# A change to a kernel

A Trainium2 kernel in raw Bass. Each change is traced through the code before it is run; then its result is given, and at the end why.

## The inputs

From the reference program:

~~~python
D_MODEL = 1024
BATCH = 1
SEQ = 512
DEPTH = 1
CONV_WIDTH = D_MODEL // 2
CONV_KERNEL = 31
N_HEADS = 8
HEAD_DIM = 64
ATT_WIDTH = N_HEADS * HEAD_DIM
N_BRANCH = 2
D_FF = -(-8 * D_MODEL // (3 * 256)) * 256
IN_COLS = 2 * CONV_WIDTH + 3 * ATT_WIDTH + N_BRANCH * D_MODEL
Q_BLOCK = 128
EPS = 1e-6
FOX_HEADS = 8
FOX_WIDTH = FOX_HEADS * HEAD_DIM
DIFF_HEADS = 4
DIFF_QK_DIM = 64
DIFF_V_DIM = 2 * DIFF_QK_DIM
DIFF_WIDTH = DIFF_HEADS * DIFF_V_DIM
MIX_WIDTH = FOX_WIDTH + DIFF_WIDTH
D_FF_2 = ((8 * D_MODEL + 767) // 768) * 256
BLOCK_Q = 128
NEG_INF = -1e30
SPLIT_SIZES = (
    FOX_WIDTH,
    FOX_WIDTH,
    FOX_WIDTH,
    FOX_HEADS,
    2 * DIFF_HEADS * DIFF_QK_DIM,
    2 * DIFF_HEADS * DIFF_QK_DIM,
    DIFF_WIDTH,
)
IN_WIDTH = sum(SPLIT_SIZES)
_drawn_inputs = setup_inputs
def setup_inputs(seed=0):
    out = dict(first_inputs(seed))
    for name, value in second_inputs(seed + 1).items():
        if name != "x":
            out[name + "_2"] = value
    return out
def setup_inputs(seed=0):
    import zlib
    import numpy as np
    out = dict(_drawn_inputs(seed))
    spreads = {}
    factors = {'pre_mix_g': 4.247,
     'post_mix_g': 4.002,
     'pre_ffn_g': 4.256,
     'post_ffn_g': 5.415,
     'conv_b': 4.513,
     'conv_ln_g': 7.31,
     'conv_ln_b': 7.859,
     'mix_norm_g_2': 4.346,
     'lambda_q1_2': 200.0,
     'lambda_k1_2': 4.554,
     'lambda_q2_2': 84.72,
     'lambda_k2_2': 23.272,
     'diff_norm_g_2': 24.225,
     'ffn_norm_g_2': 5.349,
     'final_norm_g_2': 23.182}
    for name, (base, spread) in spreads.items():
        noise = np.random.default_rng([zlib.crc32(name.encode()), seed]).standard_normal(out[name].shape)
        drawn = base * np.exp(spread * noise) if base else spread * noise
        out[name] = __import__('jax').numpy.asarray(drawn.astype(out[name].dtype))
    for name, factor in factors.items():
        out[name] = (out[name] * factor).astype(out[name].dtype)
    return out
~~~

## The kernel

This version passes the check below. Parts that the changes do not touch are left out, as marked.

~~~python
from contextlib import ExitStack
import concourse.bass as bass
from concourse import mybir
P = 128
D = 1024
SEQ = 512
KT = D // P
NB = SEQ // P
HEADS = 8
HD = 64
CT = 512 // P
TAPS = 31
PAD = TAPS - 1
FT = 2816 // P
DH = 4
# ... lines 16 to 27 left out
PLAIN = 3
BY_SEVEN = FT - PLAIN
HALF = KT // 2
TOK = SEQ // 2
# ... lines 32 to 83 left out
def build(nc, t):
    f32, f32r, bf16, i32 = mybir.dt.float32, mybir.dt.float32r, mybir.dt.bfloat16, mybir.dt.int32
    ACT, ALU, AX = mybir.ActivationFunctionType, mybir.AluOpType, mybir.AxisListType
    ctx = ExitStack()
    with ctx:
        top = [(nc.sbuf_base + 63) // 64 * 64]
        def place(name, shape, dt, at=None):
            size = 2 if dt == bf16 else 4
            for s in shape[1:]:
                size *= s
            if at is None:
                at = top[0]
                top[0] += (size + 63) // 64 * 64
            assert at + size <= 229376, name
            return nc.alloc_sbuf_tensor_at(name, shape, dt, offset=at)
        K = 1024
# ... lines 100 to 102 left out
        h_at = top[0]
# ... lines 104 to 131 left out
        t_buf = [place(f"t_buf{i}", [P, SEQ], f32) for i in range(2)]
# ... lines 133 to 138 left out
        A0 = top[0]
# ... lines 140 to 160 left out
        h_f = place("h_f", [P, KT, SEQ], f32, at=A0 + 28 * K)
        quads = [place(f"quads{i}", [P, 7 * SEQ], f32, at=A0 + 48 * K + 14 * K * ((i + BY_SEVEN) % 2))
                 for i in range(2)]
        S_AT = {"s1": 76, "s2": 84, "s4": 92}
        s_hi = {n: place(f"{n}_hi", [P, HALF, TOK], f32r, at=A0 + at * K) for n, at in S_AT.items()}
        s_lo = {n: place(f"{n}_lo", [P, HALF, TOK], f32r, at=A0 + (at + 4) * K) for n, at in S_AT.items()}
        s_f = {n: place(f"{n}_f", [P, HALF, TOK], f32, at=A0 + (at + 4) * K) for n, at in S_AT.items()}
        s_f["s3"] = place("s3_f", [P, HALF, TOK], f32, at=A0 + 24 * K)
        s_hi["s3"], s_lo["s3"] = h_hi[:, 0:HALF, TOK:SEQ], h_lo[:, 0:HALF, TOK:SEQ]
        S_ORDER = ("s1", "s2", "s4", "s3")
# ... lines 171 to 182 left out
        pt_hi = place("pt_hi", [P, WIDE], f32r, at=A0 + 80 * K)
        pt_lo = place("pt_lo", [P, WIDE], f32r, at=A0 + 85 * K)
        sel = place("sel", [P, HEADS, P], f32r, at=A0 + 90 * K)
        fc_hl = place("fc_hl", [P, SEQ], f32r, at=A0 + 94 * K)
# ... lines 187 to 195 stand in the diff
        raw_full = [sem(f"raw_full{i}") for i in range(RAW)]
        ada_in = [sem(f"ada_in{k}") for k in range(KT)]
        x_tile = [sem(f"x_tile{k}") for k in range(KT)]
        raw_used, hi_ready, panel_used, ada_dots_done = (sem("raw_used"), sem("hi_ready"), sem("panel_used"),
                                                         sem("ada_dots_done"))
        cols_in, c_in, x_again, lam_in, out_done = (sem("cols_in"), sem("c_in"), sem("x_again"),
                                                          sem("lam_in"), sem("out_done"))
        c_act, consts, consts2, tri_ready, sel_ready = (sem("c_act"), sem("consts"), sem("consts2"),
                                                        sem("tri_ready"), sem("sel_ready"))
# ... lines 205 to 207 left out
        t_ready, th_ready, h_ready, yt_ready, x_ready = (sem("t_ready"), sem("th_ready"), sem("h_ready"),
                                                         sem("yt_ready"), sem("x_ready"))
        x_even = sem("x_even")
# ... lines 211 to 213 left out
        hi_of = {n: sem(f"hi_of_{n}") for n in ("qk1", "v1", "qk2", "v2", "v3", "qk3")}
        lo_of = {n: sem(f"lo_of_{n}") for n in ("qk1", "v1", "qk2", "v2", "v3", "qk3")}
        v_done = {n: sem(f"v_done_{n}") for n in ("v1", "v2", "v3")}
# ... lines 217 to 219 left out
        x_add = {n: sem(f"x_add_{n}") for n in ("wout_a", "wout_b", "ffn_out2")}
        out_done_of = {n: sem(f"out_done_{n}") for n in ("ffn_out1", "ffn_out2", "wout_a", "wout_b")}
        silu_of, prod_of, act_hi_of, act_lo_of = (
            {n: sem(f"{what}_{n}") for n in ("ffn_in1", "ffn_in2")} for what in ("silu", "prod", "act_hi", "act_lo"))
        quad_in = [sem(f"quad_in{i}") for i in range(2)]
        hf_ready, s_made, s_hi_of, s_lo_of, t_made, unit_lo = (sem("hf_ready"), sem("s_made"), sem("s_hi_of"),
# ... lines 226 to 243 left out
        flog_b, flog_ln, fc_ready = sem("flog_b"), sem("flog_ln"), sem("fc_ready")
# ... lines 245 to 252 left out
        QK2_AT = [0, 1, 3, 4, 5, 6, 7, 8]
        K3_AT = [8, 9, 10, 11, 4, 5, 6, 7]
        QK1_BANK = [0, 1, 2, 3, 4, 5, 6, 7]
        V1_BANK = [3, 4, 5, 6]
        GATE_BANK = [7] * 9 + [0, 1, 2, 7, 0, 1, 2]
# ... lines 258 to 264 stand in the diff
        MS_BANK = {1: 7, 2: 5, 3: 6, 4: 0, 5: 1, 6: 6, 7: 0}
        CV_MEAN, CV_VAR = 3, 4
        ROOT_2, ODD_2 = 2, 4
        BY_KEY = [(0, 0, 512), (1, 512, 896), (2, 896, 1280)]
# ... lines 269 to 278 left out
        def out_last(name, m):
            if m % 4 == 3:
                return panel_used, FIRST[name] + (FT * m + FT - 1) // 8 + 1
# ... lines 282 to 286 left out
        def unit_count(s, j, part):
            return 4 * BY_SEVEN * s + UNIT_N[j, part] + 1
# ... lines 289 to 302 left out
        def _(sp):
# ... lines 304 to 311 left out
            def pair_in(s, j):
                if j >= 2:
                    sp.wait_ge(unit_lo, unit_count(s, j - 2, 2))
                elif s == 1:
                    sp.wait_ge(po_done, HEADS + DH)
# ... lines 317 to 340 left out
        def _(pool):
# ... lines 342 to 363 left out
            nc.gpsimd.tensor_scalar(mod_b[:], col("ada_b", KT, KT), 1.0, None, ALU.add).then_inc(mod_one, 1)
            pool.wait_ge(mod_one, 1)
            for k in range(KT):
                pool.wait_ge(ada_dots_done, 2 * k + 2)
                nc.gpsimd.tensor_scalar(gain[:, 0, k:k + 1], mod[:, KT + k:KT + k + 1], mod_b[:, k:k + 1],
                                        col("pre_mix_g", k), ALU.add, ALU.mult).then_inc(mod_ready, 1)
                nc.gpsimd.tensor_scalar(mod[:, k:k + 1], mod[:, k:k + 1], col("ada_b", k), None, ALU.add)\
                    .then_inc(mod_ready, 1)
            for n, (c, j) in enumerate(SUM_ORDER):
                pool.wait_ge(tap_prod, n + 3)
# ... lines 374 to 395 stand in the diff
            for at in (0, HD):
                nc.gpsimd.iota(pos_i[at:at + 1, :], pattern=[[1, SEQ]], base=0, channel_multiplier=0)\
                    .then_inc(consts2, 1)
            pool.wait_ge(consts2, 4)
            for n, off in enumerate((0, 32, 64, 96)):
                nc.gpsimd.affine_select(out=sel_f[:], in_=sel_f[:], compare_op=ALU.not_equal, fill=-1.0, base=-off,
                                        pattern=[[-1, HEADS], [0, P]], channel_multiplier=1).then_inc(consts2, 1)
                pool.wait_ge(consts2, 5 + n)
            nc.gpsimd.tensor_copy(sel[:], sel_f[:]).then_inc(sel_ready, 1)
            nc.gpsimd.tensor_copy(pos_f[:], pos_i[:]).then_inc(sel_ready, 1)
            pool.wait_ge(sel_ready, 2)
            nc.gpsimd.tensor_copy(pos[:], pos_f[:]).then_inc(sel_ready, 1)
# ... lines 408 to 414 stand in the diff
            def link(ins):
                seq[0] += 1
                ins.then_inc(act_seq, 1)
                act.wait_ge(act_seq, seq[0])
            def tables(n):
                nc.scalar.add_instruction(mybir.InstLoadActFuncSet(name=f"I-{nc.next_id()}", act_func_set_id=n))
            def prepare(name, i):
                while prepared[0] <= min(FIRST[name] + i + AHEAD, N_PANELS - 1):
                    p = prepared[0]
                    if p in UNIT:
                        src, w, made = unit_part(p)
                        act.wait_ge(t_made, made)
                    else:
                        src, w = raw[AT[p] % RAW][:], PANEL
                        act.wait_ge(raw_full[AT[p] % RAW], 16 * (AT[p] // RAW + 1))
                    if SLOT_FREE[p]:
                        act.wait_ge(panel_used, SLOT_FREE[p])
                    nc.scalar.activation(w_hi[SLOT[p]][:, 0:w], src, ACT.Copy).then_inc(hi_ready, 1)
                    prepared[0] += 1
# ... lines 434 to 448 left out
            def h_halves(n, shift_of=None, keep=False, between=None):
                for k in range(KT):
# ... lines 451 to 454 left out
                    else:
                        nc.scalar.activation(h_hi[:, k, :], t_buf[k % 2][:], ACT.Copy).then_inc(th_ready, 1)
                    if keep and shift_of:
                        nc.scalar.activation(h_f[:, k, :], t_buf[k % 2][:], ACT.Identity, bias=shift_of(k))\
                            .then_inc(hf_ready, 1)
                    elif keep:
                        nc.scalar.activation(h_f[:, k, :], t_buf[k % 2][:], ACT.Copy).then_inc(hf_ready, 1)
# ... lines 462 to 490 left out
            for c in range(CT):
# ... lines 492 to 494 left out
                nc.scalar.activation(t_buf[c % 2][:], ps[:, 2 * c + 1, :], ACT.Sigmoid).then_inc(glu_sig, 1)
# ... lines 496 to 592 left out
            for m in range(KT):
                prepare("merge", m + 1)
                act.wait_ge(mg_sum, m + 1)
                nc.scalar.activation(h_hi[:, m, :], t_buf[m % 2][:], ACT.Copy).then_inc(mg_hi, 1)
            act.wait_ge(mg_c, KT)
            nc.scalar.dma_start(x[:], t["x"]).then_inc(x_again, 16)
# ... lines 599 to 610 left out
            for k in range(KT):
                act.wait_ge(*(x_ready, k // 2 + 1) if k % 2 else (x_even, k // 2 + 1))
# ... lines 613 to 615 left out
            def ffn_in(s):
                name, seven = ("ffn_in1", "ffn_in2")[s], SEVENS[s]
                pairs0, units0 = BY_SEVEN * s, 4 * BY_SEVEN * s
                def split(i):
                    act.wait_ge(prod_of[name], i + 1)
                    nc.scalar.activation(act_hi[:, i, :], act_f[:, i, :], ACT.Copy).then_inc(act_hi_of[name], 1)
                def sum_hi(n):
                    act.wait_ge(s_made, 4 * s + n + 1)
                    nc.scalar.activation(s_hi[S_ORDER[n]][:], s_f[S_ORDER[n]][:], ACT.Copy).then_inc(s_hi_of, 1)
                for i in range(PLAIN):
# ... lines 626 to 629 left out
                    nc.scalar.activation(t_buf[i % 2][:], ps[:, 2 * i, :], ACT.Silu).then_inc(silu_of[name], 1)
# ... lines 631 to 636 left out
                def copy_out(to, bank):
                    nc.scalar.activation(to, ps[:, bank, 0:TOK], ACT.Copy).then_inc(part_out, 1)
# ... lines 639 to 648 left out
                act.wait_ge(s_made, 4 * s + 4)
                nc.scalar.activation(s_hi["s3"], s_f["s3"][:], ACT.Copy).then_inc(s_hi_of, 1)
                for j in range(BY_SEVEN):
# ... lines 652 to 682 left out
                    nc.scalar.activation(t_buf[j % 2][:, 0:TOK], t_buf[j % 2][:, 0:TOK], ACT.Silu).then_inc(part_silu, 1)
# ... lines 684 to 686 left out
                act.wait_ge(unit_lo, unit_count(s, BY_SEVEN - 1, 3))
# ... lines 688 to 703 left out
            for k in range(KT):
                act.wait_ge(x_ready, KT // 2 + k + 1)
# ... lines 706 to 708 left out
                if k == 3:
                    prepare("qk2", UNSCALED - 1 - AHEAD)
            prepare("qk2", UNSCALED - AHEAD)
            root(5)
            h_halves(2, between=lambda k: prepare("qk2", UNSCALED + 1 - AHEAD) if k == 0 else None)
            def u_tile(n):
                act.wait_ge(t_ready, 3 * KT + n + 1)
                nc.scalar.activation(m_hi[:, QK[n], :], u_out[n % 2][:], ACT.Copy).then_inc(hi_of["qk2"], 1)
            def flog_parts():
                act.wait_ge(flog_b, 2)
                link(nc.scalar.activation(t_buf[0][:], fc_f[:], ACT.Abs))
                prepare("qk2", UNSCALED + 1)
                link(nc.scalar.activation(t_buf[0][:], t_buf[0][:], ACT.Exp, scale=-1.0))
                nc.scalar.activation(t_buf[0][:], t_buf[0][:], ACT.Ln, bias=1.0).then_inc(flog_ln, 1)
            prepare("qk2", UNSCALED)
# ... lines 724 to 730 stand in the diff
                    j = QK2_AT.index(i)
                    qk_tile("qk2", i, QK2_BANK[i], QK[j], j % 2, m_hi)
            act.wait_ge(lam_dot, 2)
            nc.scalar.activation(lam_s[:, 2:4], lam_s[:, 0:2], ACT.Exp).then_inc(lam_exp, 1)
# ... lines 735 to 760 left out
            v_tiles("v2", v2_hi, V2_BANK)
# ... lines 762 to 783 left out
            def square_head(h):
                act.wait_ge(dn_clamp, h + 1)
                nc.scalar.activation(sq[h % 2][:], t_buf[h % 2][:], ACT.Square).then_inc(dn_sq, 1)
# ... lines 787 to 814 left out
            for m in range(KT):
                if m % 2 == 0:
                    prepare("wout_b", m // 2)
                act.wait_ge(x_add["wout_b"], m + 1)
# ... lines 819 to 830 left out
        def _(dve):
# ... lines 832 to 836 left out
            def feed(name, i, dots=False):
                last = min(FIRST[name] + i + AHEAD, N_PANELS - 1)
                upto = ORDER_AT[last + 1] - 1 if dots else ORDER_AT[last]
                while taken[0] <= upto:
                    kind, q = ORDER[taken[0]]
                    what, j = ITEMS[q] if kind == "item" else (kind, 0)
                    if what == "unit":
                        src, w, _ = unit_part(q)
                        dve.wait_ge(hi_ready, q + 1)
                        nc.vector.tensor_tensor(w_lo[SLOT[q]][:, 0:w], src, w_hi[SLOT[q]][:, 0:w].bitcast(f32),
                                                ALU.subtract).then_inc(unit_lo, 1)
                    elif what == "ada":
                        dve.wait_ge(raw_full[q % RAW], 16 * (q // RAW + 1))
                        nc.vector.scalar_tensor_tensor(out=raw[q % RAW][:], in0=raw[q % RAW][:], scalar=1.0,
                                                       in1=c_all[:], op0=ALU.mult, op1=ALU.mult,
                                                       accum_out=mod[:, j:j + 1]).then_inc(raw_used, 1)
                    else:
                        p = FIRST[what] + j
                        dve.wait_ge(hi_ready, p + 1)
                        nc.vector.tensor_tensor(w_lo[SLOT[p]][:], raw[q % RAW][:], w_hi[SLOT[p]][:].bitcast(f32),
                                                ALU.subtract).then_inc(raw_used, 1)
                    taken[0] += 1
            def first_sums(s, j):
                n = 4 * BY_SEVEN * s + 4 * j
                dve.wait_ge(quad_in[j % 2], 32 * (s * ((BY_SEVEN + 1 - j % 2) // 2) + j // 2 + 1))
                nc.vector.tensor_tensor(quad(j, 1), quad(j, 5), quad(j, 2), ALU.subtract).then_inc(t_made, 1)
                dve.wait_ge(t_made, n + 1)
                nc.vector.tensor_tensor(quad(j, 4), quad(j, 6), quad(j, 1), ALU.subtract).then_inc(t_made, 1)
            def second_sums(s, j):
                n = 4 * BY_SEVEN * s + 4 * j
                nc.vector.tensor_tensor(quad(j, 5), quad(j, 6), quad(j, 5), ALU.subtract).then_inc(t_made, 1)
                dve.wait_ge(t_made, n + 2)
                nc.vector.tensor_tensor(quad(j, 0), quad(j, 3), quad(j, 4), ALU.subtract).then_inc(t_made, 1)
            def normalise(n, n_root, gain_of, shift_of=None, kept=None, between=None):
                def lo(k):
                    dve.wait_ge(th_ready, H_AT[n] + k + 1)
                    if shift_of:
                        nc.vector.scalar_tensor_tensor(out=h_lo[:, k, :], in0=t_buf[k % 2][:], scalar=shift_of(k),
                                                       in1=h_hi[:, k, :].bitcast(f32), op0=ALU.add,
                                                       op1=ALU.subtract).then_inc(h_ready, 1)
                    else:
                        nc.vector.tensor_tensor(h_lo[:, k, :], t_buf[k % 2][:], h_hi[:, k, :].bitcast(f32),
                                                ALU.subtract).then_inc(h_ready, 1)
                dve.wait_ge(rstd_ready, n_root)
                for k in range(KT):
                    if k >= 2:
                        dve.wait_ge(h_ready, H_AT[n] + k - 1)
                    if k >= 2 and kept is not None:
                        dve.wait_ge(hf_ready, KT * kept + k - 1)
# ... lines 886 to 892 left out
            def add_unscaled():
                def add(k):
                    dve.wait_ge(yt_ready, KT + k + 1)
                    nc.vector.tensor_tensor(x[:, k, :], x[:, k, :], t_buf[k % 2][:], ALU.add).then_inc(x_ready, 1)
                def scaled(k):
                    if k >= 2:
                        dve.wait_ge(x_ready, KT // 2 + k - 1)
                    nc.vector.scalar_tensor_tensor(out=t_buf[k % 2][:], in0=y_ffn[:, k, :], scalar=gain[:, 3, k:k + 1],
                                                   in1=rstd[:], op0=ALU.mult, op1=ALU.mult).then_inc(yt_ready, 1)
# ... lines 902 to 918 left out
            def add_normed_2():
                def scaled(k):
                    if k >= 4 and k % 2 == 0:
                        dve.wait_ge(x_even, k // 2 - 1)
                    if k >= 3 and k % 2:
                        dve.wait_ge(x_ready, k // 2)
                    nc.vector.scalar_tensor_tensor(out=ps[:, ODD_2, :] if k % 2 else t_buf[k // 2 % 2][:],
                                                   in0=y_mix[:, k, :], scalar=gain[:, 1, k:k + 1],
                                                   in1=ps[:, ROOT_2, :], op0=ALU.mult, op1=ALU.mult)\
                        .then_inc(yt_ready, 1)
# ... lines 929 to 931 left out
                for k in range(1, KT, 2):
                    if k + 1 < KT:
                        scaled(k + 1)
                    dve.wait_ge(yt_ready, k + 1)
                    nc.vector.tensor_tensor(x[:, k, :], x[:, k, :], ps[:, ODD_2, :], ALU.add).then_inc(x_ready, 1)
                    if k + 2 < KT:
                        scaled(k + 2)
            def add_square(n, opens=False):
# ... lines 940 to 944 left out
                else:
                    nc.vector.tensor_tensor(acc[:], acc[:], sq[n % 2][:], ALU.add).then_inc(sq_used, 1)
# ... lines 947 to 959 left out
            def qk_lo_tile(name, i, bank, to, j, hi, lo, n):
                dve.wait_ge(hi_of[name], n)
                nc.vector.scalar_tensor_tensor(out=lo[:, to, :], in0=ps[:, bank, :], scalar=qk_scale[:, j:j + 1],
                                               in1=hi[:, to, :].bitcast(f32), op0=ALU.mult, op1=ALU.subtract)\
                    .then_inc(lo_of[name], 1)
            def v_tiles(name, hi, lo, banks):
                for tt in range(NB):
                    dve.wait_ge(hi_of[name], tt + 1)
                    nc.vector.tensor_tensor(lo[:, tt, :], ps[:, banks[tt], :], hi[:, tt, :].bitcast(f32),
                                            ALU.subtract).then_inc(lo_of[name], 1)
# ... lines 970 to 981 left out
            def first_lo(k):
                dve.wait_ge(th_ready, k + 1)
                nc.vector.scalar_tensor_tensor(out=h_lo[:, k, :], in0=t_buf[k % 2][:], scalar=mod[:, k:k + 1],
                                               in1=h_hi[:, k, :].bitcast(f32), op0=ALU.add,
                                               op1=ALU.subtract).then_inc(h_ready, 1)
# ... lines 987 to 1011 left out
            def softplus(h):
                zb = 3 * (h % 2)
                dve.wait_ge(z_exp, h + 1)
                for c, lo, up in BY_KEY:
                    nc.vector.scalar_tensor_tensor(out=sb_e[:, lo:up], in0=ps[:, zb + c, 0:up - lo], scalar=0.0,
                                                   in1=sb_e[:, lo:up], op0=ALU.max, op1=ALU.add).then_inc(sp_part, 1)
# ... lines 1018 to 1021 left out
                nc.vector.tensor_tensor(sb_lo[:], sb_e[:], sb_hi[:].bitcast(f32), ALU.subtract).then_inc(sp_ready, 1)
            def head_lo(h, hi, lo, ready, out):
                rows = slice(HD * (h % 2), HD * (h % 2) + HD)
                dve.wait_ge(ready, h + 1)
                nc.vector.tensor_tensor(lo[rows, h // 2, :], ps[rows, 6, :], hi[rows, h // 2, :].bitcast(f32),
                                        ALU.subtract).then_inc(out, 1)
# ... lines 1028 to 1035 left out
            for h in range(HEADS):
# ... lines 1037 to 1042 left out
                nc.vector.tensor_tensor(a_lo[:], sb_a[:], a_hi[:].bitcast(f32), ALU.subtract).then_inc(a_ready, 1)
# ... lines 1044 to 1047 left out
            for i in range(KT + 1, 2 * KT):
# ... lines 1049 to 1051 left out
                if i == 11:
                    dve.wait_ge(cv_mean, 1)
                    for c in range(CT):
                        nc.vector.scalar_tensor_tensor(out=conv[:, c, :], in0=ps[:, CV_MEAN, :],
                                                       scalar=-float(D // 512), in1=conv[:, c, :], op0=ALU.mult,
                                                       op1=ALU.add).then_inc(cv_sub, 1)
                if i == 13:
# ... lines 1059 to 1063 left out
                    for c in range(CT):
                        dve.wait_ge(cv_hi_s, c + 1)
                        nc.vector.tensor_tensor(cv_lo[:, c, :], conv[:, c, :], cv_hi[:, c, :].bitcast(f32),
                                                ALU.subtract).then_inc(cv_ready, 1)
            dve.wait_ge(gate_sig, 2)
            def merge_lo(m):
                dve.wait_ge(mg_hi, m + 1)
                nc.vector.tensor_tensor(h_lo[:, m, :], t_buf[m % 2][:], h_hi[:, m, :].bitcast(f32), ALU.subtract)\
                    .then_inc(mg_lo, 1)
            feed("merge", 0)
            for m in range(KT):
# ... lines 1075 to 1080 left out
                nc.vector.tensor_tensor(t_buf[m % 2][:], ps[:, bank_c, :], gate_c[:, m, :], ALU.mult)\
# ... lines 1082 to 1084 left out
                nc.vector.tensor_tensor(t_buf[m % 2][:], t_buf[m % 2][:], sq[m % 2][:], ALU.add).then_inc(mg_sum, 1)
                if m < KT - 1:
                    feed("merge", m + 1)
                merge_lo(m)
            feed("wo", 0, dots=True)
            link(nc.vector.memset(acc[:], 0.0))
# ... lines 1091 to 1099 stand in the diff
            link(nc.vector.scalar_tensor_tensor(out=gain[:, 2, :], in0=mod[:, 32:40], scalar=1.0,
                                                in1=col("pre_ffn_g", 0, KT), op0=ALU.add, op1=ALU.mult))
            dve.wait_ge(y_out["wo"], KT)
            dve.wait_ge(x_again, 16)
            add_normed_2()
            normalise(1, 3, lambda k: gain[:, 2, k:k + 1], lambda k: mod[:, 24 + k:25 + k], kept=0)
            def ffn_in(s):
                name, seven = ("ffn_in1", "ffn_in2")[s], SEVENS[s]
                pairs0 = BY_SEVEN * s
                up = acc
                def split_lo(i):
                    dve.wait_ge(act_hi_of[name], i + 1)
                    nc.vector.tensor_tensor(act_lo[:, i, :], act_f[:, i, :], act_hi[:, i, :].bitcast(f32),
                                            ALU.subtract).then_inc(act_lo_of[name], 1)
                def sum_lo(n):
                    dve.wait_ge(s_made, 4 * s + min(n + 2, 4))
                    dve.wait_ge(s_hi_of, 4 * s + n + 1)
# ... lines 1117 to 1124 stand in the diff
                    dve.wait_ge(panel_used, FIRST[name] + 2 * i + 2)
                    dve.wait_ge(silu_of[name], i + 1)
                    nc.vector.tensor_tensor(act_f[:, i, :], ps[:, 2 * i + 1, :], t_buf[i % 2][:], ALU.mult)\
                        .then_inc(prod_of[name], 1)
# ... lines 1129 to 1133 left out
                def second_tokens(j):
                    dve.wait_ge(part_out, 4 * (pairs0 + j) + U3_OUT)
                    nc.vector.tensor_tensor(up[:, TOK:SEQ], sq[1][:, 0:TOK], sq[1][:, TOK:SEQ], ALU.add)\
                        .then_inc(part_sum, 1)
                def product(j):
                    dve.wait_ge(part_silu, 2 * (pairs0 + j) + SILU_C21)
                    dve.wait_ge(part_sum, 3 * (pairs0 + j) + C22)
                    nc.vector.tensor_tensor(act_f[:, PLAIN + j, :], up[:], t_buf[j % 2][:], ALU.mult)\
                        .then_inc(prod_of[name], 1)
                dve.wait_ge(s_hi_of, 4 * s + 4)
                nc.vector.tensor_tensor(s_lo["s3"], s_f["s3"][:], s_hi["s3"].bitcast(f32), ALU.subtract)\
                    .then_inc(s_lo_of, 1)
# ... lines 1146 to 1152 stand in the diff
                    if more:
                        first_sums(s, j + 1)
                    if j:
                        feed(seven, UNIT_N[j - 1, 3])
                    if more:
                        second_sums(s, j + 1)
# ... lines 1159 to 1166 left out
                    dve.wait_ge(prod_of[name], PLAIN + max(j - 1, 0))
                    nc.vector.tensor_tensor(t_buf[j % 2][:, 0:TOK], ps[:, bank_c, 0:TOK], sq[0][:, 0:TOK], ALU.add)\
# ... lines 1169 to 1172 left out
                    dve.wait_ge(prod_of[name], PLAIN + j)
                    nc.vector.tensor_tensor(up[:, 0:TOK], ps[:, bank_b, 0:TOK], sq[0][:, TOK:SEQ], ALU.add)\
# ... lines 1175 to 1179 left out
                second_tokens(BY_SEVEN - 1)
# ... lines 1181 to 1183 left out
                product(BY_SEVEN - 1)
                dve.wait_ge(prod_of[name], FT)
                link(nc.vector.memset(acc[:], 0.0))
                feed(out, 2 - AHEAD)
                for n in range(11, FT):
                    split_lo(n)
            ffn_in(0)
            for m in range(KT):
                for i in range(22 * m // 8, 22 * (m + 1) // 8):
                    feed("ffn_out1", i)
                if m == KT - 1:
                    feed("qk2", UNSCALED - 2 - AHEAD)
                add_square(3 * KT + m)
            dve.wait_ge(raw_used, AT[FIRST["ffn_out1"] + 11])
            link(nc.vector.tensor_tensor(mod[:, 40:48], mod[:, 40:48], col("ada_b", 40, KT), ALU.add))
            link(nc.vector.tensor_tensor(gain[:, 3, :], mod[:, 40:48], col("post_ffn_g", 0, KT), ALU.mult))
# ... lines 1200 to 1205 stand in the diff
                dve.wait_ge(panel_used, FIRST["qk2"] + 3)
                nc.vector.tensor_tensor(sq[1][:], ps[:, QK2_BANK[2], :], rstd[:], ALU.mult).then_inc(flog_b, 1)
                dve.wait_ge(flog_b, 1)
                nc.vector.tensor_scalar(fc_f[:], sq[1][:], col("b_forget_2"), None, ALU.add).then_inc(flog_b, 1)
                dve.wait_ge(flog_b, 2)
                link(nc.vector.tensor_scalar(t_buf[1][:], fc_f[:], 0.0, None, ALU.min))
                feed("qk2", UNSCALED + 1)
# ... lines 1213 to 1215 left out
                link(nc.vector.tensor_tensor_scan(acc[:], t_buf[1][:], t_buf[0][:], 0.0, ALU.add, ALU.subtract))
                link(nc.vector.tensor_copy(fc_hl[0:32, :], acc[0:32, :]))
                link(nc.vector.tensor_tensor(sq[0][0:32, :], acc[0:32, :], fc_hl[0:32, :].bitcast(f32), ALU.subtract))
# ... lines 1219 to 1221 left out
            def u_tile(n):
                i = U_TILES[n]
                dve.wait_ge(panel_used, FIRST["qk2"] + UNSCALED)
                if n >= 2:
                    dve.wait_ge(lo_of["qk2"], QK2_OUT.index(U_TILES[n - 2]) + 1)
                nc.vector.scalar_tensor_tensor(out=u_out[n % 2][:], in0=ps[:, QK2_BANK[i], :],
                                               scalar=qk_scale[:, n % 2:n % 2 + 1], in1=rstd[:], op0=ALU.mult,
                                               op1=ALU.mult).then_inc(t_ready, 1)
            def u_tile_lo(n):
                dve.wait_ge(hi_of["qk2"], QK2_OUT.index(U_TILES[n]) + 1)
                nc.vector.tensor_tensor(m_lo[:, QK[n], :], u_out[n % 2][:], m_hi[:, QK[n], :].bitcast(f32),
                                        ALU.subtract).then_inc(lo_of["qk2"], 1)
            feed("qk2", UNSCALED)
            flog_sums()
            u_tile_lo(0)
# ... lines 1237 to 1243 stand in the diff
                elif n >= 2:
                    j = QK2_AT.index(i)
                    qk_lo_tile("qk2", i, QK2_BANK[i], QK[j], j % 2, m_hi, m_lo, n + 1)
            dve.wait_ge(lam_in, 16)
# ... lines 1248 to 1252 left out
            link(nc.vector.tensor_tensor(lam_s[:, 4:5], lam_s[:, 3:4], lam_s[:, 2:3], ALU.subtract))
            link(nc.vector.tensor_scalar(lam_s[:, 5:6], lam_s[:, 4:5], -LAM_INIT, None, ALU.add))
# ... lines 1255 to 1306 left out
            v_tiles("v2", v2_hi, v2_lo, V2_BANK)
# ... lines 1308 to 1336 left out
            def mean_head(h):
# ... lines 1338 to 1343 left out
                nc.vector.scalar_tensor_tensor(out=rstd[:], in0=mean, scalar=EPS, in1=down[:],
                                               op0=ALU.add, op1=ALU.mult).then_inc(dn_eps, 1)
# ... lines 1346 to 1349 left out
            def lo_head(h):
                dve.wait_ge(dn_hi, h + 1)
                nc.vector.scalar_tensor_tensor(out=m_lo[:, 8 + h, :], in0=o_diff[:, h, :], scalar=lam_s[:, 6:7],
                                               in1=m_hi[:, 8 + h, :].bitcast(f32), op0=ALU.mult,
                                               op1=ALU.subtract).then_inc(dn_ready, 1)
            def fox_part(m):
                dve.wait_ge(*half_last("wout_a", m))
                nc.vector.tensor_tensor(x[:, m, :], x[:, m, :], ps[:, 7, :], ALU.add).then_inc(x_add["wout_a"], 1)
# ... lines 1358 to 1364 left out
            for h in range(DH):
# ... lines 1366 to 1373 left out
                if h + 1 < DH:
# ... lines 1375 to 1381 left out
                    lo_head(h - 1)
            mean_head(DH - 1)
            normalise_head(DH - 1)
            lo_head(DH - 1)
# ... lines 1386 to 1403 stand in the diff
            for m in range(KT):
                for i in range(22 * m // 8, 22 * (m + 1) // 8):
                    feed("ffn_out2", i)
                dve.wait_ge(*out_last("ffn_out2", m))
                nc.vector.tensor_tensor(x[:, m, :], x[:, m, :], ps[:, OUT_BANK[m], :], ALU.add)\
# ... lines 1409 to 1415 left out
        def _(pe):
# ... lines 1417 to 1548 left out
            def stick_out(n):
# ... lines 1550 to 1552 left out
                else:
                    pe.wait_ge(lo_of["v1"], NB)
                cols_ = slice(P * (n // 2), P * (n // 2) + P)
                weighted_v(lambda kb: (v_hi[:, kb, cols_], v_lo[:, kb, cols_]), (a_hi, a_lo), pv_done)
            def gate(i):
                if 0 < i <= KT:
                    pe.wait_ge(gate_out, i)
                elif i == 0:
                    pe.wait_ge(lo_of["qk1"], 8)
# ... lines 1562 to 1566 left out
            pe.wait_ge(lo_of["qk1"], 3)
# ... lines 1568 to 1571 left out
            pe.wait_ge(lo_of["v1"], 3)
# ... lines 1573 to 1625 left out
            pe.wait_ge(yt_ready, 1)
# ... lines 1627 to 1629 left out
            def ffn_in(s, n):
# ... lines 1631 to 1637 left out
                def a11(k):
                    return h_hi[:, k, first], h_lo[:, k, first]
                def a12(k):
                    return h_hi[:, HALF + k, first], h_lo[:, HALF + k, first]
                def a22(k):
                    return h_hi[:, HALF + k, second], h_lo[:, HALF + k, second]
                def s3(k):
# ... lines 1645 to 1656 left out
                def last_product(j):
                    u = unit(j, 3)
                    pe.wait_ge(part_out, 4 * (pairs0 + j) + U3_OUT)
                    part(ps[:, banks_of(j)[0], first], u, 0, a22, False).then_inc(panel_used, 1)
                pe.wait_ge(prod_of[name], 2)
                for j in range(BY_SEVEN):
# ... lines 1663 to 1667 left out
                    part(ps[:, bank_a, first], u, 1, a11).then_inc(part_done, 1)
                    if j == 0:
                        pe.wait_ge(s_lo_of, sums0 + 1)
                    part(ps[:, bank_b, first], u, 0, sums("s1")).then_inc(panel_used, 1)
# ... lines 1672 to 1677 left out
                    part(ps[:, bank_a, first], u, 1, sums("s2"), False).then_inc(part_done, 1)
                    if j:
                        pe.wait_ge(part_sum, 3 * (n - 1) + C11)
                    part(ps[:, bank_c, first], u, 0, a12).then_inc(panel_used, 1)
# ... lines 1682 to 1685 left out
                    part(ps[:, bank_b, first], u, 1, sums("s4"), False).then_inc(part_done, 1)
                    pe.wait_ge(part_out, 4 * n + U2_OUT)
                    part(ps[:, bank_a, first], u, 0, s3, False).then_inc(panel_used, 1)
                last_product(BY_SEVEN - 1)
            def ffn_out(name, ins_name):
                for m in range(KT):
                    for k in range(FT):
# ... lines 1693 to 1697 left out
                        if k == 0:
                            pe.wait_ge(prod_of[ins_name], PLAIN if m < 2 else FT)
                        ins = mul(ps[:, OUT_BANK[m], :], panel(name, i, P * part),
                                  (act_hi[:, k, :], act_lo[:, k, :]), k == 0, k == FT - 1)
                        if part == 7:
                            ins.then_inc(panel_used, 1)
                        elif k == FT - 1:
                            ins.then_inc(out_done_of[name], 1)
            ffn_in(0, H_AT[1])
            ffn_out("ffn_out1", "ffn_in1")
# ... lines 1708 to 1712 left out
            pe.wait_ge(yt_ready, KT + 1)
            busy(2, 4)
            pe.wait_ge(x_ready, KT // 2 + 1)
# ... lines 1716 to 1718 left out
            many_tiles("qk2", range(UNSCALED - 1), QK2_BANK, lambda k: u_hi[:, k, :], lambda k: u_lo[k][:], U_AT)
            sum_over_features(5)
            tile("qk2", UNSCALED - 1, QK2_BANK[UNSCALED - 1], u)
            two_tiles("qk2", UNSCALED, UNSCALED + 1, QK2_BANK[UNSCALED:UNSCALED + 2], h,
# ... lines 1723 to 1729 stand in the diff
                for qb in range(NB):
                    bank, at = Q_BANK[qb]
                    if n and qb != 1:
                        pe.wait_ge(s_exp, NB * (n - 1) + max(qb + 1, 2))
# ... lines 1734 to 1744 left out
            def transpose_map(n, buf):
# ... lines 1746 to 1748 left out
                else:
                    pe.wait_ge(lo_of["v3"], NB)
# ... lines 1751 to 1759 left out
            def diff_scores(n):
                i = (n - HEADS) // 2
                pe.wait_ge(lo_of["qk3"], 5 + i)
# ... lines 1763 to 1769 left out
            def qk3(i):
                pe.wait_ge(lo_of["qk3"], i) if i else pe.wait_ge(lo_of["v3"], 2)
                tile("qk3", i, 7, h)
            pe.wait_ge(lo_of["qk2"], 5)
            pe.wait_ge(fc_ready, 3)
            pe.wait_ge(sel_ready, 3 + DH)
# ... lines 1776 to 1803 left out
            def fox_part(m):
                if m % 2 == 0:
                    halves_ready("wout_a", m // 2)
                pe.wait_ge(x_add["wout_a"], m) if m else pe.wait_ge(lo_of["qk3"], 8)
# ... lines 1808 to 1832 left out
            def wout_part(m, k):
                ins = mul(ps[:, WOUT_BANK[m], :], panel("wout_b", m // 2, P * (CT * (m % 2) + k)),
                          (m_hi[:, 8 + k, :], m_lo[:, 8 + k, :]), k == 0, k == CT - 1)
                if k == CT - 1:
                    ins.then_inc(panel_used if m % 2 else out_done_of["wout_b"], 1)
# ... lines 1838 to 1844 left out
            for m in range(4, KT):
                halves_ready("wout_b", m // 2)
                if m == 7:
                    pe.wait_ge(x_add["wout_b"], 1)
# ... lines 1849 to 1897 left out
        "qk2": np.insert(by_tile(w2[:, 0:1024])[qk_order], 2, by_tile(flog), axis=0),
# ... lines 1899 to 1902 left out
        "wout_b": by_tile(g["w_out_2"][0][512:]),
# ... lines 1904 to 1907 left out
    feed, t = {}, {}
# ... lines 1909 to 1917 left out
~~~

## The check

Each version is built for the chip and then run in the instruction-level simulator with its race detector on. The run must end, and the outputs must be finite and agree with the reference within bounds. A version can fail by a data race, a semaphore race, a deadlock, NaN or inf, wrong values, a read of memory that it has not written, or a refusal by the build. The simulator fills memory that was never written with NaN and refuses most reads of bytes that still belong to an earlier tile.

## Change 1, to the kernel above

~~~diff
--- before.py
+++ after.py
@@ -187,9 +187,9 @@
         pos = place("pos", [P, SEQ], f32r, at=A0 + 96 * K)
         slope = place("slope", [P, DH, P], f32r, at=A0 + 98 * K)
         fc_f = place("fc_f", [P, SEQ], f32, at=A0 + 64 * K)
-        sel_f = place("sel_f", [P, HEADS, P], f32, at=A0 + 66 * K)
-        pos_f = place("pos_f", [P, SEQ], f32, at=A0 + 70 * K)
-        pos_i = place("pos_i", [P, SEQ], i32, at=A0 + 72 * K)
+        sel_f = place("sel_f", [P, HEADS, P], f32, at=h_at + 16 * K)
+        pos_f = place("pos_f", [P, SEQ], f32, at=h_at + 20 * K)
+        pos_i = place("pos_i", [P, SEQ], i32, at=h_at + 22 * K)
         ps = ctx.enter_context(nc.psum_tensor("ps", [P, 8, SEQ], f32))
         def sem(name):
             return ctx.enter_context(nc.semaphore(name))
@@ -258,7 +258,7 @@
         MERGE_BANK = [(5, 6), (1, 2)]
         WO_BANK = [3, 4, 7, 0]
         OUT_BANK = [4, 5, 6, 7, 0, 1, 2, 3]
-        QK2_BANK = [3, 4, 5, 6, 7, 0, 1, 2, 3]
+        QK2_BANK = [3, 4, 5, 6, 7, 0, 1, 2, 5]
         V2_BANK = [7, 3, 4, 5]
         V3_BANK = [6, 7, 3, 4]
         WOUT_BANK = [0, 1, 2, 3, 4, 5, 7, 0]
@@ -374,22 +374,7 @@
                 if n >= 2:
                     pool.wait_ge(pool_tap, n - 1)
                 nc.gpsimd.tensor_tensor(conv[:, c, :], conv[:, c, :], tap_buf[n % 3][:], ALU.add).then_inc(pool_tap, 1)
-            def by_seven(s):
-                a11, a12 = h_f[:, 0:HALF, 0:TOK], h_f[:, HALF:KT, 0:TOK]
-                a21, a22 = h_f[:, 0:HALF, TOK:SEQ], h_f[:, HALF:KT, TOK:SEQ]
-                pool.wait_ge(hf_ready, KT * (s + 1))
-                nc.gpsimd.tensor_tensor(s_f["s1"][:], a21, a22, ALU.add).then_inc(s_made, 1)
-                pool.wait_ge(s_made, 4 * s + 1)
-                nc.gpsimd.tensor_tensor(s_f["s2"][:], s_f["s1"][:], a11, ALU.subtract).then_inc(s_made, 1)
-                pool.wait_ge(s_made, 4 * s + 2)
-                nc.gpsimd.tensor_tensor(s_f["s4"][:], a12, s_f["s2"][:], ALU.subtract).then_inc(s_made, 1)
-                nc.gpsimd.tensor_tensor(s_f["s3"][:], a11, a21, ALU.subtract).then_inc(s_made, 1)
-            pool.wait_ge(x_again, 16)
-            for k in range(0, KT, 2):
-                pool.wait_ge(yt_ready, k + 1)
-                nc.gpsimd.tensor_tensor(x[:, k, :], x[:, k, :], t_buf[k // 2 % 2][:], ALU.add).then_inc(x_even, 1)
-            by_seven(0)
-            pool.wait_ge(x_ready, KT // 2 + KT)
+            pool.wait_ge(prod_of["ffn_in1"], FT)
             nc.gpsimd.memset(sel_f[:], 0.0).then_inc(consts2, 1)
             nc.gpsimd.memset(pos_i[:], 0).then_inc(consts2, 1)
             pool.wait_ge(consts2, 2)
@@ -408,7 +393,6 @@
             for h in range(DH):
                 nc.gpsimd.tensor_scalar(slope[:, h, :], ones_d[:], D * 2.0 ** (-8.0 * (h + 1) / DH), None,
                                         ALU.mult).then_inc(sel_ready, 1)
-            by_seven(1)
         @block.scalar
         def _(act):
             seq, prepared = [0], [0]
@@ -724,7 +708,7 @@
             flog_parts()
             for n, i in enumerate(QK2_OUT):
                 if n == 4:
-                    prepare("v2", 0)
+                    prepare("v2", -1)
                 if i in U_TILES:
                     u_tile(U_TILES.index(i))
                 else:
@@ -1091,9 +1075,9 @@
             for m in range(KT):
                 feed("wo", m, dots=m < 3)
                 add_square(KT + m)
-                if m in (4, 5):
-                    first_sums(0, m - 4)
-                    second_sums(0, m - 4)
+                if m == 4:
+                    first_sums(0, 0)
+                    second_sums(0, 0)
             dve.wait_ge(raw_used, AT[FIRST["ffn_in1"]])
             link(nc.vector.tensor_tensor(mod[:, 16:40], mod[:, 16:40], col("ada_b", 16, 24), ALU.add))
             link(nc.vector.tensor_tensor(gain[:, 1, :], mod[:, 16:24], col("post_mix_g", 0, KT), ALU.mult))
@@ -1117,8 +1101,25 @@
                     which = S_ORDER[n]
                     nc.vector.tensor_tensor(s_lo[which][:], s_f[which][:], s_hi[which][:].bitcast(f32),
                                             ALU.subtract).then_inc(s_lo_of, 1)
+                def first_token_sums():
+                    a11 = h_f[:, 0:HALF, 0:TOK]
+                    a21, a22 = h_f[:, 0:HALF, TOK:SEQ], h_f[:, HALF:KT, TOK:SEQ]
+                    dve.wait_ge(hf_ready, KT * (s + 1))
+                    nc.vector.tensor_tensor(s_f["s1"][:], a21, a22, ALU.add).then_inc(s_made, 1)
+                    dve.wait_ge(s_made, 4 * s + 1)
+                    nc.vector.tensor_tensor(s_f["s2"][:], s_f["s1"][:], a11, ALU.subtract).then_inc(s_made, 1)
+                def second_token_sums():
+                    a11, a12 = h_f[:, 0:HALF, 0:TOK], h_f[:, HALF:KT, 0:TOK]
+                    a21 = h_f[:, 0:HALF, TOK:SEQ]
+                    dve.wait_ge(s_made, 4 * s + 2)
+                    nc.vector.tensor_tensor(s_f["s4"][:], a12, s_f["s2"][:], ALU.subtract).then_inc(s_made, 1)
+                    nc.vector.tensor_tensor(s_f["s3"][:], a11, a21, ALU.subtract).then_inc(s_made, 1)
                 for i in range(PLAIN):
                     feed(name, 2 * i)
+                    if i == 0:
+                        first_token_sums()
+                        feed(name, 1)
+                        second_token_sums()
                     if i == 1:
                         sum_lo(2)
                     feed(name, 2 * i + 1)
@@ -1146,7 +1147,7 @@
                 for j in range(BY_SEVEN):
                     n, (bank_a, bank_b, bank_c) = pairs0 + j, banks_of(j)
                     last = j == BY_SEVEN - 1
-                    more = 0 < j < BY_SEVEN - 1
+                    more = j < BY_SEVEN - 1
                     feed(seven, UNIT_N[j, 0])
                     if j:
                         second_tokens(j - 1)
@@ -1200,6 +1201,7 @@
             dve.wait_ge(y_out["ffn_out1"], KT)
             add_unscaled()
             feed("qk2", UNSCALED - AHEAD)
+            dve.wait_ge(sel_ready, 3 + DH)
             normalise(2, 5, lambda k: col("mix_norm_g_2", k),
                       between=lambda k: feed("qk2", UNSCALED + 1 - AHEAD) if k == 0 else None)
             def flog_sums():
@@ -1237,7 +1239,7 @@
             u_tile_lo(1)
             for n, i in enumerate(QK2_OUT):
                 if n == 4:
-                    feed("v2", 0)
+                    feed("v2", -1)
                 if n >= 2 and i in U_TILES:
                     u_tile(U_TILES.index(i))
                     u_tile_lo(U_TILES.index(i))
@@ -1386,18 +1388,20 @@
             link(nc.vector.memset(acc[:], 0.0))
             dve.wait_ge(x_add["wout_a"], KT)
             def wout_step(m):
-                if m % 2 == 0:
-                    feed("wout_b", m // 2)
+                if m == 0:
+                    feed("wout_b", 0)
                 dve.wait_ge(*half_last("wout_b", m))
                 nc.vector.tensor_tensor(x[:, m, :], x[:, m, :], ps[:, WOUT_BANK[m], :], ALU.add)\
                     .then_inc(x_add["wout_b"], 1)
+                if m and m % 2 == 0:
+                    feed("wout_b", m // 2)
             wout_step(0)
             for m in range(1, KT):
                 wout_step(m)
                 add_square(5 * KT + m - 1)
-                if m in (3, 4):
-                    first_sums(1, m - 3)
-                    second_sums(1, m - 3)
+                if m == 3:
+                    first_sums(1, 0)
+                    second_sums(1, 0)
             add_square(6 * KT - 1)
             normalise(3, 6, lambda k: col("ffn_norm_g_2", k), kept=1)
             ffn_in(1)
@@ -1723,7 +1727,7 @@
                       lambda k: (h_ready, H_AT[2] + k + 1))
             for i in range(UNSCALED + 2, 9):
                 if i == 8:
-                    pe.wait_ge(lo_of["qk2"], 1)
+                    pe.wait_ge(flog_b, 1)
                 tile("qk2", i, QK2_BANK[i], h)
             def softmax_scores(n, q_tile, k_tile, row_term):
                 rows = rows_of(n)
~~~

### Trace

1. The diff in order.
 - `sel_f`, `pos_f`, `pos_i` move from A0 + 66/70/72 K to `h_at` + 16/20/22 K.
 - `QK2_BANK[8]` goes from 3 to 5.
 - On Pool, `by_seven` is removed, as are the `x_again` wait, the even-k loop adding into `x` with `x_even` increments, both `by_seven` calls and the `x_ready` wait; a wait on `prod_of["ffn_in1"]` at FT is added.
 - ACT: `prepare("v2", 0)` becomes -1.
 - DVE, wo loop: `first_sums`/`second_sums` only for j = 0.
 - DVE, `ffn_in`: `first_token_sums` and `second_token_sums` write `s_f` and increment `s_made`.
 - DVE: `more` now includes j = 0.
 - DVE: a wait on `sel_ready` 3 + DH before `normalise(2, ...)`.
 - DVE: `feed("v2", -1)`, then `wout_step` feeds later, and pair 1's sums leave the wout loop.
 - PE: tile 8 of qk2 waits on `flog_b` 1 in place of `lo_of["qk2"]` 1.

2. Moved constants. `sel_f` takes 8·128·4 = 4096 bytes, `h_at` + 16 K to 20 K; `pos_f` and `pos_i` take 2048 each, ending at 24 K. The placement of `h_hi` and `h_lo` is in lines left out; if `h_lo` begins at `h_at` + 16 K, these lie on its lower half. Are they ordered against FFN reads of `h_lo`? Pool starts after `prod_of["ffn_in1"]` reaches 22. The last product needs `part_sum` and `part_silu`, which rest on the last pair's matmuls, and TensorE matmuls complete in program order. On the far side, `normalise(2)` rewrites `h_lo` only after `sel_ready` 7: the copies `sel`, `pos_f`, `pos` give 3 and the four slopes give 4. The count matches. Pool's internal waits on `consts2` (2, 4, 5 to 8) are unchanged.

3. `QK2_BANK[8]` = 5 shares bank 5 with tile 2, the forget logits. Who reads tile 2 last? DVE: `nc.vector.tensor_tensor(sq[1][:], ps[:, QK2_BANK[2], :], rstd[:], ALU.mult).then_inc(flog_b, 1)`. The later add reads `sq[1]`, not PSUM. PE waits for `flog_b` 1 before tile 8, so bank 5 is free; the old wait protected bank 3, which tile 8 no longer writes.

4. Removal of `by_seven`. Its four `s_made` increments per FFN now come from DVE. For s = 0: `s1` gives 1, the wait on 1 passes, `s2` gives 2, then `second_token_sums` waits for 2 and `s4`, `s3` give 3 and 4. For s = 1 the same with 5 to 8. `s2` reads `s1` behind a semaphore, as the Trainium skill's Vector page demands for a same-engine read-after-write. `hf_ready` 8 and 16 are ACT's `h_f` copies. The operands are fp32 in SBUF, shapes [P, 4, 256]. `sum_lo(2)` at i = 1 waits for `s_made` 4, already issued by i = 0.

5. Pair sums. BY_SEVEN = 22 - 3 = 19. At j = 0 `more` is now true, so `first_sums(s, 1)` runs; for s = 0 it waits `quad_in[1]` at 32·(0 + 0 + 1) = 32 and `t_made` at 4 + 1 = 5. Pair 0 already gave 4, so 5 comes from its own first subtraction. A middle trip, j = 9, makes pair 10 at n = 40 as before; the last, j = 18, has `more` false. For s = 1, pair 0 starts from n = 76 = 4·19. Each pair is still made once, in order.

6. The removed even loop. Which waits went with it? The old Pool code did, for k = 0, 2, 4, 6, `x[:, k, :] += t_buf[k // 2 % 2]` with `.then_inc(x_even, 1)`. No added line carries this out. The DVE's `add_normed_2` is untouched: its adding loop is `for k in range(1, KT, 2)`, so it adds only odd k, into `x_ready`. Its `scaled` puts even products into `t_buf` and leaves the add to somebody else.

7. Could another printed line raise `x_even`? The name appears at its creation, in DVE's `scaled` as `dve.wait_ge(x_even, k // 2 - 1)`, and in ACT's `act.wait_ge(*(x_ready, k // 2 + 1) if k % 2 else (x_even, k // 2 + 1))`. ACT wants 1, 2, 3, 4 for k = 0, 2, 4, 6, exactly the four increments of the removed loop. Lines 929 to 931 are left out; in their place, between the definition of `scaled` and the odd loop, the opening calls are needed, and they are unchanged. An even-tile add hidden there would have doubled the Pool's add in the passing version.

8. The loop by hand on DVE. At k = 1: `scaled(2)` has no wait, the wait `yt_ready` 2 passes, x[1] is added and `x_ready` becomes 1; `scaled(3)` waits `x_ready` 1 and passes. At k = 3: `scaled(4)` meets `k >= 4 and k % 2 == 0` and waits for `x_even` ≥ 1. The value is 0. DVE's queue is in order, so DVE stands there. ACT, at k = 0 of its loop over squares, waits for `x_even` 1 and stands too. PE goes past `yt_ready` 1, but its later work needs halves from ACT and DVE.

9. Can Pool free them? Its next line after the taps is `pool.wait_ge(prod_of["ffn_in1"], FT)`. Those 22 increments come from DVE inside `ffn_in(0)`, which follows `add_normed_2`. So Pool waits on DVE, and nothing left on Pool's printed path raises `x_even` either.

10. Remaining places. `prepare("v2", -1)` and `feed("v2", -1)` shorten the lookahead by one panel on both engines alike; later v2 calls take up the rest. `wout_step` moves the feed for m = 2, 4, 6 behind that step's add: at m = 2 `half_last("wout_b", 2)` needs panel 1, which the feed of panel 0 covers if AHEAD is at least 1; AHEAD's value is in lines left out. All of this lies after the stop in step 8 and cannot be met first. The `sel_ready` wait of step 2 is not reached either.

11. Weighing. Before the stop, the altered work is only pair 0's sums, unchanged in content, and the reduced wo-loop work, which drops accesses. No earlier race or unwritten read is visible there, and nothing in the new operands would make the build refuse. The missing producer of `x_even` holds on every schedule: DVE at `scaled(4)` and ACT at k = 0 are expected to wait for ever. Missing adds to even x tiles would give wrong values, but the run should never get that far. Forecast: a deadlock.

Verdict before the run: it deadlocks (chance of passing: 3 in 100).

### Result

The version deadlocked.

~~~text
DeadlockException: Deadlock detected!
simulate(): machine quiescent with 54 timeline(s) still parked — deadlock:
  core 0 I-1566: parked on SemWait { wait: SyncWait { sync_type: semaphore, id: 145, ant_name: Some("x_even"), wait_mode: sem_ge_imm, wait_value: Some(1), wait_reg: None }, receive_overhead_ns: 4 }
  core 0 I-360: parked on SemWait { wait: SyncWait { sync_type: semaphore, id: 119, ant_name: Some("raw_used"), wait_mode: sem_ge_imm, wait_value: Some(79), wait_reg: None }, receive_overhead_ns: 0 }
  core 0 I-4185: parked on SemWait { wait: SyncWait { sync_type: semaphore, id: 145, ant_name: Some("x_even"), wait_mode: sem_ge_imm, wait_value: Some(1), wait_reg: None }, receive_overhead_ns: 7 }
[cut]
~~~

## Trying a fix

Steps 6 to 9 found it: I-1566 and I-4185 both stand at `x_even` 1, whose four increments the change deleted together with `by_seven`. I-360, short of `raw_used` 79, is likely a consequence; the message is cut. Pool needs its `x_again` wait and even adds back before `prod_of["ffn_in1"]`.

~~~diff
--- before.py
+++ after.py
@@ -375,4 +375,8 @@
                     pool.wait_ge(pool_tap, n - 1)
                 nc.gpsimd.tensor_tensor(conv[:, c, :], conv[:, c, :], tap_buf[n % 3][:], ALU.add).then_inc(pool_tap, 1)
+            pool.wait_ge(x_again, 16)
+            for k in range(0, KT, 2):
+                pool.wait_ge(yt_ready, k + 1)
+                nc.gpsimd.tensor_tensor(x[:, k, :], x[:, k, :], t_buf[k // 2 % 2][:], ALU.add).then_inc(x_even, 1)
             pool.wait_ge(prod_of["ffn_in1"], FT)
             nc.gpsimd.memset(sel_f[:], 0.0).then_inc(consts2, 1)
~~~

The four adds raise `x_even` to 4, which frees `scaled(4)`, `scaled(6)` and ACT's even tiles, and Pool reaches `prod_of["ffn_in1"]` only afterwards, so no circle forms. The token sums stay on DVE. The deadlock hid everything later: the constants laid over `h_at`, bank 5 for tile 8, and pair 1's later sums against the lookahead, whose AHEAD is not printed. These look ordered where printed, so a pass is likelier than not. Chance of passing: 70 in 100.

The patched version passed the check.

The run confirms that the restored producer cures the deadlock and that the simulator accepts the change's other edits beside it; it was not run on a chip. The patch adds no order beyond the original Pool loop. It gives up only the deletion of that loop: the token sums stay on DVE, and the later constants, bank 5 and the later feeds stay too.

## Why change 1 failed

A `wait_ge` for 1 or more whose semaphore has no producer is never met. The Trainium skill's page on debugging hangs lists unsatisfiable semaphore waits as a cause of kernel hangs, so a chip would hang too (not run). Before the change, Pool's loop supplied one increment with each even-tile add, ahead of everything on Pool that depended on the FFN.

The trace in hindsight. The forecast before the run, a deadlock, was right. Steps 6 to 9 decided it, and they hold.

Step 7 rested on left-out lines 929 to 931, and the message settles that nothing there raises `x_even` to 1. Step 2 rested on the unseen placement of `h_hi` and `h_lo`, and step 10 on the unseen `AHEAD`.

The doubts about the moved constants, bank 5 and the later feeds lie past the stop. The deadlock does not settle them; the patched version, which keeps all those edits, shows that the simulator accepts them.

To carry over. When a block of one engine's work is deleted or moved, list every semaphore it increments and find, for each wait that remains on it, lines that still raise it to the wait's count and do not themselves depend on that wait; here `s_made` got a new producer and `x_even` did not.
